# MoE expert loop: narrow experts interleaved with wide ones, with matching changes to expert order, prefetch points and PSUM banks

A Trainium2 kernel in Tile, reviewed for correctness before it was run.

## The reference

~~~python
import math
import jax, jax.numpy as jnp
from jax import lax
import numpy as np
D_MODEL = 1024
BATCH = 1
SEQ = 256
DEPTH = 2
CHUNK = 64
Q_BLOCK = 128
RMS_EPS = 1e-6
CONV_WIDTH = 4
MLA_HEADS = 4
MLA_NOPE = 128
MLA_ROPE = 64
MLA_V = 128
MLA_QK_DIM = MLA_NOPE + MLA_ROPE
MLA_Q_RANK = 512
MLA_KV_RANK = 256
MLA_WIDTH = MLA_HEADS * MLA_V
MLA_SCALE = MLA_QK_DIM ** -0.5
ROPE_THETA = 10000.0
LRU_WIDTH = 512
LRU_BLOCKS = 8
LRU_BLOCK = LRU_WIDTH // LRU_BLOCKS
LRU_C = 8.0
GDN_HEADS = 4
GDN_DK = 128
GDN_DV = 128
GDN_WIDTH = GDN_HEADS * GDN_DV
D_MIX = MLA_WIDTH + LRU_WIDTH + GDN_WIDTH
IN_WIDTHS = (MLA_Q_RANK, MLA_KV_RANK, MLA_ROPE, LRU_WIDTH, LRU_WIDTH, GDN_HEADS * GDN_DK, GDN_HEADS * GDN_DK, GDN_WIDTH, GDN_WIDTH, GDN_HEADS, GDN_HEADS)
D_IN = sum(IN_WIDTHS)
D_FF_DENSE = 2816
N_EXPERTS = 8
TOP_K = 2
D_FF_EXPERT = 3584
N_DENSE = (DEPTH + 1) // 2
N_MOE = DEPTH // 2
kernel_name = "hybrid_mla_rglru_gdn_moe_trunk"
def rmsnorm(x, gain):
    xf = x.astype(jnp.float32)
    y = xf * lax.rsqrt(jnp.mean(xf * xf, axis=-1, keepdims=True) + RMS_EPS)
    return (y * gain.astype(jnp.float32)).astype(x.dtype)
def l2norm(x):
    return x * lax.rsqrt(jnp.sum(x * x, axis=-1, keepdims=True) + RMS_EPS)
def causal_depthwise_conv(x, w):
    c = x.shape[-1]
    return lax.conv_general_dilated(x, w[:, None, :].astype(x.dtype), window_strides=(1,), padding=[(w.shape[0] - 1, 0)], dimension_numbers=('NWC', 'WIO', 'NWC'), feature_group_count=c)
def rope_tables(positions):
    inv_freq = ROPE_THETA ** (-jnp.arange(0, MLA_ROPE, 2, dtype=jnp.float32) / MLA_ROPE)
    ang = positions.astype(jnp.float32)[..., None] * inv_freq
    return jnp.cos(ang), jnp.sin(ang)
def apply_rope(x, cos, sin):
    half = x.shape[-1] // 2
    x1 = x[..., :half].astype(jnp.float32)
    x2 = x[..., half:].astype(jnp.float32)
    c = cos[:, :, None, :]
    s = sin[:, :, None, :]
    return jnp.concatenate([x1 * c - x2 * s, x2 * c + x1 * s], axis=-1).astype(x.dtype)
def chunk_causal_attention(q, k, v):
    b, s, h, dqk = q.shape
    n_blocks = s // Q_BLOCK
    q_blocks = jnp.moveaxis(q.reshape(b, n_blocks, Q_BLOCK, h, dqk), 1, 0)
    key_chunk = jnp.arange(s) // CHUNK
    def one_block(args):
        blk, q_blk = args
        scores = jnp.einsum('bqhd,bkhd->bhqk', q_blk, k, preferred_element_type=jnp.float32) * MLA_SCALE
        q_chunk = (blk * Q_BLOCK + jnp.arange(Q_BLOCK)) // CHUNK
        visible = q_chunk[:, None] >= key_chunk[None, :]
        probs = jax.nn.softmax(jnp.where(visible, scores, -jnp.inf), axis=-1)
        return jnp.einsum('bhqk,bkhd->bqhd', probs.astype(v.dtype), v)
    out = lax.map(one_block, (jnp.arange(n_blocks), q_blocks))
    return jnp.moveaxis(out, 0, 1).reshape(b, s, h, v.shape[-1])
def mla_mixer(c_q, c_kv, k_rope, cos, sin, q_norm, w_uq, kv_norm, w_ukv, q_head_norm, k_head_norm, out_norm):
    b, s, _ = c_q.shape
    q = (rmsnorm(c_q, q_norm) @ w_uq).reshape(b, s, MLA_HEADS, MLA_QK_DIM)
    kv = (rmsnorm(c_kv, kv_norm) @ w_ukv).reshape(b, s, MLA_HEADS, MLA_NOPE + MLA_V)
    k_nope, v = kv[..., :MLA_NOPE], kv[..., MLA_NOPE:]
    k_pe = jnp.broadcast_to(k_rope[:, :, None, :], (b, s, MLA_HEADS, MLA_ROPE))
    k = jnp.concatenate([k_nope, k_pe], axis=-1)
    q = rmsnorm(q, q_head_norm)
    k = rmsnorm(k, k_head_norm)
    q = jnp.concatenate([q[..., :MLA_NOPE], apply_rope(q[..., MLA_NOPE:], cos, sin)], axis=-1)
    k = jnp.concatenate([k[..., :MLA_NOPE], apply_rope(k[..., MLA_NOPE:], cos, sin)], axis=-1)
    o = chunk_causal_attention(q, k, v)
    return rmsnorm(o.reshape(b, s, MLA_WIDTH), out_norm)
def linear_recurrence(a, u):
    def combine(left, right):
        a_l, b_l = left
        a_r, b_r = right
        return a_l * a_r, a_r * b_l + b_r
    _, h = lax.associative_scan(combine, (a, u), axis=1)
    return h
def rglru_mixer(x_in, gate_in, conv_w, conv_b, w_a, b_a, w_x, b_x, lam, out_norm):
    b, s, _ = x_in.shape
    xc = (causal_depthwise_conv(x_in, conv_w) + conv_b).astype(jnp.float32)
    xg = xc.reshape(b, s, LRU_BLOCKS, LRU_BLOCK)
    r = jax.nn.sigmoid(jnp.einsum('bsgi,gij->bsgj', xg, w_a.astype(jnp.float32)).reshape(b, s, LRU_WIDTH) + b_a.astype(jnp.float32))
    i = jax.nn.sigmoid(jnp.einsum('bsgi,gij->bsgj', xg, w_x.astype(jnp.float32)).reshape(b, s, LRU_WIDTH) + b_x.astype(jnp.float32))
    log_a = -LRU_C * r * jax.nn.softplus(-lam.astype(jnp.float32))
    a = jnp.exp(log_a)
    u = jnp.sqrt(-jnp.expm1(2.0 * log_a)) * (i * xc)
    h = linear_recurrence(a, u)
    y = h * jax.nn.gelu(gate_in.astype(jnp.float32))
    return rmsnorm(y, out_norm).astype(x_in.dtype)
def chunk_gated_delta_rule(q, k, v, g, beta):
    b, s, h, dk = q.shape
    dv = v.shape[-1]
    nc = s // CHUNK
    def to_chunks(t):
        return jnp.moveaxis(t.reshape((b, nc, CHUNK) + t.shape[2:]), 3, 1)
    q, k, v, g, beta = map(to_chunks, (q * dk ** -0.5, k, v, g, beta))
    g = jnp.cumsum(g, axis=-1)
    idx = jnp.arange(CHUNK)
    causal = idx[:, None] >= idx[None, :]
    strict = idx[:, None] > idx[None, :]
    gdiff = g[..., :, None] - g[..., None, :]
    decay = jnp.where(causal, jnp.exp(jnp.where(causal, gdiff, 0.0)), 0.0)
    k_beta = k * beta[..., None]
    a_low = jnp.where(strict, jnp.einsum('bhncd,bhnsd->bhncs', k_beta, k) * decay, 0.0)
    rhs = jnp.concatenate([v * beta[..., None], k_beta * jnp.exp(g)[..., None]], axis=-1)
    sol = lax.linalg.triangular_solve(a_low, rhs, left_side=True, lower=True, unit_diagonal=True)
    u, w = sol[..., :dv], sol[..., dv:]
    attn_intra = jnp.einsum('bhncd,bhnsd->bhncs', q, k) * decay
    q_decayed = q * jnp.exp(g)[..., None]
    k_to_end = k * jnp.exp(g[..., -1:] - g)[..., None]
    chunk_decay = jnp.exp(g[..., -1])
    def step(state, inp):
        u_c, w_c, qd_c, att_c, ke_c, dec_c = inp
        v_new = u_c - jnp.einsum('bhcd,bhde->bhce', w_c, state)
        o_c = jnp.einsum('bhcd,bhde->bhce', qd_c, state) + jnp.einsum('bhcs,bhse->bhce', att_c, v_new)
        state = state * dec_c[..., None, None] + jnp.einsum('bhcd,bhce->bhde', ke_c, v_new)
        return state, o_c
    xs = tuple(jnp.moveaxis(t, 2, 0) for t in (u, w, q_decayed, attn_intra, k_to_end, chunk_decay))
    _, o = lax.scan(step, jnp.zeros((b, h, dk, dv), jnp.float32), xs)
    return jnp.transpose(jnp.moveaxis(o, 0, 2), (0, 2, 3, 1, 4)).reshape(b, s, h, dv)
def gdn_mixer(q_in, k_in, v_in, z_in, a_in, b_in, conv_w, a_log, dt_bias, out_norm):
    bsz, s, _ = q_in.shape
    qkv = jax.nn.silu(causal_depthwise_conv(jnp.concatenate([q_in, k_in, v_in], axis=-1), conv_w)).astype(jnp.float32)
    qd = GDN_HEADS * GDN_DK
    q = l2norm(qkv[..., :qd].reshape(bsz, s, GDN_HEADS, GDN_DK))
    k = l2norm(qkv[..., qd:2 * qd].reshape(bsz, s, GDN_HEADS, GDN_DK))
    v = qkv[..., 2 * qd:].reshape(bsz, s, GDN_HEADS, GDN_DV)
    beta = jax.nn.sigmoid(b_in.astype(jnp.float32))
    g = -jnp.exp(a_log.astype(jnp.float32)) * jax.nn.softplus(a_in.astype(jnp.float32) + dt_bias.astype(jnp.float32))
    o = chunk_gated_delta_rule(q, k, v, g, beta)
    z = z_in.astype(jnp.float32).reshape(bsz, s, GDN_HEADS, GDN_DV)
    o = rmsnorm(o, out_norm) * jax.nn.silu(z)
    return o.reshape(bsz, s, GDN_WIDTH).astype(q_in.dtype)
def swiglu(h, w_gate, w_up, w_down):
    return (jax.nn.silu(h @ w_gate) * (h @ w_up)) @ w_down
def moe_swiglu(h, router_w, w_gate, w_up, w_down):
    b, s, d = h.shape
    t = h.reshape(b * s, d)
    logits = (t @ router_w).astype(jnp.float32)
    top_val, top_idx = lax.top_k(logits, TOP_K)
    gates = jax.nn.softmax(top_val, axis=-1)
    combine = jnp.sum(jax.nn.one_hot(top_idx, N_EXPERTS, dtype=jnp.float32) * gates[..., None], axis=1)
    out = jnp.zeros_like(t)
    for e in range(N_EXPERTS):
        out = out + combine[:, e:e + 1].astype(t.dtype) * swiglu(t, w_gate[e], w_up[e], w_down[e])
    return out.reshape(b, s, d)
def setup_inputs(seed: int = 0) -> dict:
    key = jax.random.key(seed)
    ks = list(jax.random.split(key, 48))
    def nk():
        return ks.pop()
    def nrm(shape, scale):
        return scale * jax.random.normal(nk(), shape, jnp.float32)
    def gain(shape):
        return 1.0 + 0.02 * jax.random.normal(nk(), shape, jnp.float32)
    L = DEPTH
    x = jax.random.normal(nk(), (BATCH, SEQ, D_MODEL), jnp.float32)
    steps = jax.random.randint(nk(), (BATCH, SEQ), 1, 3, dtype=jnp.int32)
    offset = jax.random.randint(nk(), (BATCH, 1), 0, 4096, dtype=jnp.int32)
    positions = offset + jnp.cumsum(steps, axis=1, dtype=jnp.int32) - steps[:, :1]
    u_lam = jax.random.uniform(nk(), (L, LRU_WIDTH), jnp.float32, 0.9, 0.999)
    a0 = u_lam ** (1.0 / LRU_C)
    lru_lambda = jnp.log(a0) - jnp.log1p(-a0)
    dt = jnp.exp(jax.random.uniform(nk(), (L, GDN_HEADS), jnp.float32, math.log(1e-3), math.log(1e-1)))
    gdn_dt_bias = dt + jnp.log(-jnp.expm1(-dt))
    gdn_a_log = jnp.log(jax.random.uniform(nk(), (L, GDN_HEADS), jnp.float32, 1.0, 16.0))
    return {
        'x': x,
        'positions': positions,
        'mix_norm': gain((L, D_MODEL)),
        'w_in': nrm((L, D_MODEL, D_IN), D_MODEL ** -0.5),
        'mla_q_norm': gain((L, MLA_Q_RANK)),
        'mla_w_uq': nrm((L, MLA_Q_RANK, MLA_HEADS * MLA_QK_DIM), MLA_Q_RANK ** -0.5),
        'mla_kv_norm': gain((L, MLA_KV_RANK)),
        'mla_w_ukv': nrm((L, MLA_KV_RANK, MLA_HEADS * (MLA_NOPE + MLA_V)), MLA_KV_RANK ** -0.5),
        'mla_q_head_norm': gain((L, MLA_QK_DIM)),
        'mla_k_head_norm': gain((L, MLA_QK_DIM)),
        'mla_out_norm': gain((L, MLA_WIDTH)),
        'lru_conv_w': nrm((L, CONV_WIDTH, LRU_WIDTH), CONV_WIDTH ** -0.5),
        'lru_conv_b': nrm((L, LRU_WIDTH), 0.02),
        'lru_w_a': nrm((L, LRU_BLOCKS, LRU_BLOCK, LRU_BLOCK), LRU_BLOCK ** -0.5),
        'lru_b_a': nrm((L, LRU_WIDTH), 0.02),
        'lru_w_x': nrm((L, LRU_BLOCKS, LRU_BLOCK, LRU_BLOCK), LRU_BLOCK ** -0.5),
        'lru_b_x': nrm((L, LRU_WIDTH), 0.02),
        'lru_lambda': lru_lambda,
        'lru_out_norm': gain((L, LRU_WIDTH)),
        'gdn_conv_w': nrm((L, CONV_WIDTH, 2 * GDN_HEADS * GDN_DK + GDN_WIDTH), CONV_WIDTH ** -0.5),
        'gdn_a_log': gdn_a_log,
        'gdn_dt_bias': gdn_dt_bias,
        'gdn_out_norm': gain((L, GDN_DV)),
        'w_out': nrm((L, D_MIX, D_MODEL), D_MIX ** -0.5),
        'ffn_norm': gain((L, D_MODEL)),
        'dense_w_gate': nrm((N_DENSE, D_MODEL, D_FF_DENSE), D_MODEL ** -0.5),
        'dense_w_up': nrm((N_DENSE, D_MODEL, D_FF_DENSE), D_MODEL ** -0.5),
        'dense_w_down': nrm((N_DENSE, D_FF_DENSE, D_MODEL), D_FF_DENSE ** -0.5),
        'router_w': nrm((N_MOE, D_MODEL, N_EXPERTS), D_MODEL ** -0.5),
        'moe_w_gate': nrm((N_MOE, N_EXPERTS, D_MODEL, D_FF_EXPERT), D_MODEL ** -0.5),
        'moe_w_up': nrm((N_MOE, N_EXPERTS, D_MODEL, D_FF_EXPERT), D_MODEL ** -0.5),
        'moe_w_down': nrm((N_MOE, N_EXPERTS, D_FF_EXPERT, D_MODEL), D_FF_EXPERT ** -0.5),
    }
def reference(x, positions, mix_norm, w_in, mla_q_norm, mla_w_uq, mla_kv_norm, mla_w_ukv, mla_q_head_norm, mla_k_head_norm, mla_out_norm, lru_conv_w, lru_conv_b, lru_w_a, lru_b_a, lru_w_x, lru_b_x, lru_lambda, lru_out_norm, gdn_conv_w, gdn_a_log, gdn_dt_bias, gdn_out_norm, w_out, ffn_norm, dense_w_gate, dense_w_up, dense_w_down, router_w, moe_w_gate, moe_w_up, moe_w_down):
    cos, sin = rope_tables(positions)
    split_at = tuple(int(v) for v in np.cumsum(IN_WIDTHS)[:-1])
    for layer in range(DEPTH):
        h = rmsnorm(x, mix_norm[layer])
        (c_q, c_kv, k_rope, lru_x, lru_gate, g_q, g_k, g_v, g_z, g_a, g_b) = jnp.split(h @ w_in[layer], split_at, axis=-1)
        y_mla = mla_mixer(c_q, c_kv, k_rope, cos, sin, mla_q_norm[layer], mla_w_uq[layer], mla_kv_norm[layer], mla_w_ukv[layer], mla_q_head_norm[layer], mla_k_head_norm[layer], mla_out_norm[layer])
        y_lru = rglru_mixer(lru_x, lru_gate, lru_conv_w[layer], lru_conv_b[layer], lru_w_a[layer], lru_b_a[layer], lru_w_x[layer], lru_b_x[layer], lru_lambda[layer], lru_out_norm[layer])
        y_gdn = gdn_mixer(g_q, g_k, g_v, g_z, g_a, g_b, gdn_conv_w[layer], gdn_a_log[layer], gdn_dt_bias[layer], gdn_out_norm[layer])
        x = x + jnp.concatenate([y_mla, y_lru, y_gdn], axis=-1) @ w_out[layer]
        h = rmsnorm(x, ffn_norm[layer])
        if layer % 2 == 0:
            x = x + swiglu(h, dense_w_gate[layer // 2], dense_w_up[layer // 2], dense_w_down[layer // 2])
        else:
            x = x + moe_swiglu(h, router_w[layer // 2], moe_w_gate[layer // 2], moe_w_up[layer // 2], moe_w_down[layer // 2])
    return x
_drawn_inputs = setup_inputs
def setup_inputs(seed=0):
    import zlib
    import numpy as np
    out = dict(_drawn_inputs(seed))
    spreads = {}
    factors = {'mla_k_head_norm': 3.228, 'lru_b_a': 4.76, 'lru_b_x': 8.0}
    for name, (base, spread) in spreads.items():
        noise = np.random.default_rng([zlib.crc32(name.encode()), seed]).standard_normal(out[name].shape)
        drawn = base * np.exp(spread * noise) if base else spread * noise
        out[name] = __import__('jax').numpy.asarray(drawn.astype(out[name].dtype))
    for name, factor in factors.items():
        out[name] = (out[name] * factor).astype(out[name].dtype)
    return out
~~~

## The kernel before

This version passed the check below.

Parts that the change does not touch are left out, as marked.

~~~python
from contextlib import ExitStack
import numpy as np
import concourse.bass as bass
import concourse.tile as tile
from concourse import mybir
F32 = mybir.dt.float32
F32R = mybir.dt.float32r
BF16 = mybir.dt.bfloat16
I32 = mybir.dt.int32
AF = mybir.ActivationFunctionType
ALU = mybir.AluOpType
AX = mybir.AxisListType
PSUM = bass.MemoryType.PSUM
P = 128
D = 1024
S = 256
NT = S // P
KD = D // P
DEPTH = 2
EPS = 1e-6
NEG = -1.0e30
HEADS = 4
SCALE = 192.0 ** -0.5
DK_SCALE = 128.0 ** -0.5
FF = 2816
KF = FF // P
NE = 8
FE = 3584
NG = FE // 512
KE = FE // P
RAW = 5
RAW2 = 5
AHEAD = 1
FREE = 2
ON_ACT = {
# ... lines 36 to 38 left out
HEAD = ("q", "h", "h")
HLSEQ = "aaabaaa"
RP = 4
PLAN = {
    0: """
        stats! gdn_in stats stats gdn_in! gdn_in gdn_in! gdn_in! gdn_in! gdn_in gdn_in gdn_in gdn_in! gdn_in
        gdn_in gdn_in! gdn_in! gdn_in gdn_in prm misc gdn_in misc gdn_in gdn_in gdn gdn gdn gdn! gdn gdn!
        gdn! gdn gdn gdn setup lru_in gdn! gdn gdn gdn gdn gdn! gdn! gdn! lru_in gdn gdn lru_in lru_in! gdn!
        lru_in! gdn! lru_out lru_in! lru_in lru_out lru_in lru_out lru_out! gdn! lru_in gdn mla_in lru_out
        gdn! mla_in lru_out mla_in lru_out mla_in! mla_in mla_qkv! mla_in mla_qkv! mla_in! attn mla_qkv!
        mla_in mla_in! mla_qkv mla_qkv! mla_qkv! mla_qkv mla_qkv mla_qkv zgate mla_qkv! mla_qkv mla_qkv
        mla_qkv mla_qkv! mla_qkv attn attn attn! mla_qkv mla_qkv! attn! gdn_out! attn! attn attn zgate
        zgate! zgate! zgate wo1! attn! attn! wo1 attn! gdn_out! gdn_out! free wo1! attn! wo1 wo0 wo0 wo0!
        wo0 wo2 wo1 wo2 wo2! wo0 wo2 wo2
    """.split(),
    1: """
        gdn_in! stats stats gdn_in stats! gdn_in gdn_in! gdn_in gdn_in gdn_in! gdn_in! gdn_in gdn_in gdn_in!
        gdn_in gdn_in gdn_in gdn_in gdn_in gdn_in! gdn_in! prm! misc gdn_in lru_in misc gdn gdn gdn! gdn!
        lru_in gdn gdn gdn! gdn! gdn gdn! gdn! gdn lru_in gdn! gdn! gdn! lru_in gdn lru_in! gdn! gdn gdn gdn
        lru_in gdn gdn! lru_in gdn! gdn! gdn! lru_in lru_out lru_out! lru_out lru_in lru_out mla_in! mla_in!
        lru_out lru_out lru_out! mla_in attn! mla_in! mla_in mla_in! mla_qkv mla_in mla_qkv! mla_qkv! mla_in
        mla_in mla_qkv mla_qkv mla_qkv mla_qkv mla_qkv zgate mla_qkv! mla_qkv mla_qkv mla_qkv mla_qkv!
        mla_qkv! mla_qkv mla_qkv attn attn! attn attn! mla_qkv attn! zgate attn attn! zgate attn! attn zgate
        zgate wo1 attn gdn_out! wo1 gdn_out! gdn_out wo1 attn! wo1 wo0 wo0 wo0 wo0 wo2! wo2 wo1 wo2! free
        wo2 wo0 wo2
    """.split(),
}
HL2 = 3
HL = 3
LATE = 4
HP = P // 2
NARROW = 3
ORDER = (None, 0, 3, 4, 1, 5, 6, 2)
YB = 6
PRM = [
    ("mixg", 8), ("ffng", 8), ("qng", 4), ("kvng", 2), ("lcw", 16), ("lcb", 4), ("lba", 4), ("lbx", 4),
    ("log", 4), ("gcw", 48), ("gog", 1), ("qhn", 1), ("khn", 1), ("qhr", 64), ("khr", 64), ("alog", 4),
    ("dtb", 4), ("mog", 512), ("wa", 512), ("wx", 512),
]
CST = [
    ("ident", 128), ("tri", 128), ("suf", 128), ("neg", 128), ("lev", 5 * 32), ("id32", 32), ("iota", 128), ("ifreq", 32),
    ("before", 64), ("lam", 8), ("rw", 64),
]
def _offsets(spec):
    o, r = {}, 0
    for n, w in spec:
        o[n] = (r, w)
        r += w
    return o, r
PRM_OFF, NPRM = _offsets(PRM)
NPRM_A = PRM_OFF["mog"][0]
CST_OFF, NCST = _offsets(CST)
def body(tc, A, out, layers=DEPTH):
    nc = tc.nc
    V, SC, G, SY = nc.vector, nc.scalar, nc.gpsimd, nc.sync
    keep = tc.keep_in_program_order
    pinned = [False]
    class Ordered:
        def _emit(self, f, *a, **k):
            i = f(*a, **k)
# ... lines 99 to 106 left out
    T = Ordered()
# ... lines 108 to 112 left out
    def mk(pool, shape, dt, tag):
        return pool.tile(shape, dt, tag=tag, name=nm(tag))
    with top:
        cpool = top.enter_context(tc.tile_pool(name="cpool", bufs=1))
        rawp = top.enter_context(tc.tile_pool(name="rawp", bufs=RAW))
        hlp = top.enter_context(tc.tile_pool(name="hlp", bufs=HL))
        yp = top.enter_context(tc.tile_pool(name="yp", bufs=YB))
        small = top.enter_context(tc.tile_pool(name="small", bufs=2))
        xp = top.enter_context(tc.tile_pool(name="xp", bufs=1))
        psum = top.enter_context(ExitStack())
        pgd = psum.enter_context(tc.tile_pool(name="pgd", bufs=3, space=PSUM))
        ptp = psum.enter_context(tc.tile_pool(name="ptp", bufs=2, space=PSUM))
        pmm = psum.enter_context(tc.tile_pool(name="pmm", bufs=3, space=PSUM))
# ... lines 126 to 153 left out
        def rsqrt_into(dst, src, scale, eps):
            n = list(src.shape)
            V.tensor_scalar(dst, src, scale, eps, ALU.mult, ALU.add)
            G.tensor_tensor(out=dst, in0=dst, in1=mhalf[:, 0:1].to_broadcast(n) if len(n) == 2 else
                            mhalf[:, 0:1].unsqueeze(2).to_broadcast(n), op=ALU.pow)
        def softplus_into(dst, x, n):
# ... lines 160 to 178 left out
        def open_raw2():
            raw2 = top.enter_context(tc.tile_pool(name="raw2", bufs=RAW2))
            hl2.append(top.enter_context(tc.tile_pool(name="hl2", bufs=HL2)))
# ... lines 182 to 186 left out
        def ht_tile(tag):
            return gp[-1].tile([P, 512], F32R, tag=tag, name=nm(tag), bufs=2)
        def load(src, n=2048, halves=False):
            kind = head.pop(0) if head else "r"
            if kind != "r":
                if kind == "h":
                    bufs = [mk(hl2[0], [P, 1024], F32R, x) for x in "hl"]
                elif kind == "y":
                    bufs = [mk(yp, [P, 1024], F32R, "y") for _ in range(2)]
                else:
                    bufs = [ht_tile(x) for _ in range(2) for x in ("hth", "htl")]
                w = n // len(bufs)
                bufs = [b.bitcast(F32) for b in bufs]
                for q, b in enumerate(bufs):
                    SY.dma_start(b, src[:, w * q:w * q + w])
                m = len(bufs) // 2
                return [bufs[:m], bufs[m:]]
            pool, tag = raw_pools[rawi[0] % len(raw_pools)]
            rawi[0] += 1
            t = mk(pool, [P, 2048], F32, tag)
            if rawi[0] == 1 or halves:
# ... lines 208 to 210 left out
                SY.dma_start(t[:, n // 2:n], src[:, n // 2:])
            else:
                SY.dma_start(t[:, :n], src)
            return [[t[:, q:min(q + 1024, n)]] for q in range(0, n, 1024)]
        def split(pieces):
            n = sum(w.shape[1] for w in pieces)
            pool = hl_pools[hli[0] % len(hl_pools)]
            hli[0] += 1
            h = mk(pool, [P, 1024], F32R, "h")
            lo = mk(pool, [P, 1024], F32R, "l")
            at = 0
            for w in pieces:
                c = slice(at, at + w.shape[1])
                at += w.shape[1]
                SC.activation(h[:, c], w, AF.Copy)
                V.tensor_tensor(out=lo[:, c], in0=w, in1=h[:, c].bitcast(F32), op=ALU.subtract)
            return h[:, :n], lo[:, :n]
        def chunk(src, nk, cols, halves=False):
            parts = []
            for half in early.pop() if early else load(src, nk * cols, halves):
                h, lo = split(half)
                kn = h.shape[1] // cols
# ... lines 233 to 240 left out
        def proj_steps(parts, xh, xl, pool, tag):
            ps = mk(pool, [P, 2, S], F32, tag)
            n = len(parts)
            for k, (h, lo) in enumerate(parts):
                if k == n // 2:
                    yield
                for b in range(2):
                    hb, lb = h[:, b * P:(b + 1) * P], lo[:, b * P:(b + 1) * P]
                    T.matmul(ps[:, b], lhsT=hb, rhs=xh[:, k], start=k == 0 and b == 0, stop=False,
                             skip_group_check=True)
                    T.matmul(ps[:, b], lhsT=hb, rhs=xl[:, k], start=False, stop=False, skip_group_check=True)
# ... lines 252 to 265 left out
        def setup():
# ... lines 267 to 272 left out
            ang = small.tile([P, NT, 32], F32, tag="ang", name="ang", bufs=1)
# ... lines 274 to 280 left out
            k = small.tile([P, NT, 32], F32, tag="rk", name="rk", bufs=1)
# ... lines 282 to 286 left out
            cosa = small.tile([P, NT, 32], F32, tag="cosa", name="cosa", bufs=1)
# ... lines 288 to 310 left out
        def token_stats(sqv, nk, scale, rtok, rbc, ps_pool, ps_tag, to_sbuf=True):
            red = small.tile([P, S], F32, tag="red", name=nm("red"), bufs=1)
# ... lines 313 to 322 left out
            for t in range(NT):
                T.matmul(psb[:, t * P:(t + 1) * P], lhsT=rtok[:, t:t + 1].to_broadcast([P, P]), rhs=ident,
                         start=True, stop=True)
            if not to_sbuf:
                return psb[:, :S]
            SC.activation(rbc, psb[:, :S], AF.Copy)
# ... lines 329 to 331 left out
        def mixer(l):
            with ExitStack() as st:
                st_m = st.enter_context(ExitStack())
                mp = st_m.enter_context(tc.tile_pool(name=f"mix{l}", bufs=1))
                def b2k(shape=None, tag="g2k", dt=F32, bufs=8):
                    return mp.tile(shape or [P, 4, P], dt, tag=tag, name=nm(tag), bufs=bufs)
                def yhl(tag):
                    return mk(yp, [P, 1024], F32R, "y").rearrange("p (k t) -> p k t", k=4)
                def m4k(tag="m4k", dt=F32, shape=None, bufs=9):
                    return mp.tile(shape or [P, 4, S], dt, tag=tag, name=nm(tag), bufs=bufs)
                def on_act(site):
                    return site in ON_ACT[l]
                def copy(site, dst, src, scale=None):
                    if on_act(site):
                        SC.activation(dst, src, AF.Copy, scale=1.0 if scale is None else scale)
                    elif scale is None:
                        V.tensor_copy(dst, src)
                    else:
                        V.tensor_scalar_mul(dst, src, scale)
                def by_head(site, dst, src, factor):
                    if on_act(site):
                        for h in range(HEADS):
                            SC.activation(dst[:, h], src[:, h], AF.Copy, scale=factor[:, h:h + 1])
                    else:
                        V.tensor_tensor(out=dst, in0=src, in1=bc(factor, list(dst.shape), 2), op=ALU.mult)
                def head_squares(site, dst, sq, src):
                    if on_act(site):
                        for h in range(HEADS):
                            SC.activation(sq[:, h], src[:, h], AF.Square, accum_out=dst[:, h:h + 1])
                    else:
                        SC.activation(sq, src, AF.Square)
                        V.tensor_reduce(out=dst, in_=sq, axis=AX.X, op=ALU.add)
# ... lines 364 to 378 left out
                def conv4(cb, co, wname, blk0, bias=None):
                    w = R(l, wname)
                    for b in range(2):
                        c0 = (blk0 + b) * 4
                        SC.activation(co[:, b], cb[:, b, 0:S], AF.Identity, scale=w[:, c0:c0 + 1],
                                      bias=0.0 if bias is None else bias[:, blk0 + b:blk0 + b + 1])
                        for j in range(1, 4):
                            V.scalar_tensor_tensor(co[:, b], cb[:, b, j:j + S], w[:, c0 + j:c0 + j + 1],
# ... lines 387 to 431 left out
                def gdn_in():
# ... lines 433 to 437 left out
                    for i in range(6):
                        ps = yield from w_in(i)
                        cb = mp.tile([P, 2, S + 3], F32, tag="cb", name=nm("cb"), bufs=2)
# ... lines 441 to 444 left out
                        if i < 4:
# ... lines 446 to 451 left out
                            sums(i, sq)
                        else:
                            t = b2k([P, 2, S], "v2k", bufs=2)
                            SC.activation(t, co, AF.Silu)
# ... lines 456 to 458 left out
                def gdn():
# ... lines 460 to 501 left out
                    AA = [aad[:, 0], aad[:, 1], aao]
# ... lines 503 to 514 left out
                    NS = NT * HEADS
# ... lines 516 to 518 left out
                    def nbm(m):
                        t = mp.tile([P, NS, 32], F32, tag="nbm", name=nm("nbm"), bufs=2)
# ... lines 521 to 527 left out
                    def small_t(tag, dt=F32):
                        return mp.tile([P, NS, 32], dt, tag=tag, name=nm(tag), bufs=1)
# ... lines 530 to 722 left out
                def mla_qkv():
# ... lines 724 to 783 left out
                    for t in range(NT):
# ... lines 785 to 795 left out
                        s2 = small.tile([P, 64], F32, tag="s2k", name=nm("s2k"), bufs=1)
# ... lines 797 to 902 left out
                def advance(name, whole):
# ... lines 904 to 908 left out
                    if name in ("prm", "setup"):
                        if name not in gens and (name != "setup" or l == 0):
                            gens[name] = None
                            stages[name]()
                        return
                    if name not in gens:
                        gens[name] = stages[name]()
                    g = gens[name]
                    while g is not None:
                        try:
                            next(g)
                        except StopIteration:
                            g = gens[name] = None
                        if not whole:
                            break
                for name in PLAN[l]:
                    pinned[0] = name.endswith("!")
                    advance(name.rstrip("*!"), name.endswith("*"))
                pinned[0] = False
                assert all(g is None for g in gens.values()), [n for n, g in gens.items() if g is not None]
        def dense(l):
            with ExitStack() as st:
                fp = st.enter_context(tc.tile_pool(name=f"ffn{l}", bufs=1))
# ... lines 932 to 937 left out
                def gate(f, ps):
                    g1 = fp.tile([P, S], F32, tag="g1", name=nm("g1"), bufs=2)
                    V.tensor_tensor(out=g1, in0=ps[:, 0], in1=rbc, op=ALU.mult)
                    sg = fp.tile([P, S], F32, tag="sg", name=nm("sg"), bufs=2)
                    SC.activation(sg, g1, AF.Silu)
                    G.tensor_tensor(out=sg, in0=sg, in1=rbc, op=ALU.mult)
                    hd = fp.tile([P, S], F32, tag="hd", name=nm("hd"), bufs=2)
# ... lines 945 to 951 left out
                        stats = norm_stats(rbc, rtok, ptp, "tp")
                    if f < 3:
                        pinned[0] = f > 0
                        next(stats, None)
                    if f > 1:
                        while waiting:
                            gate(*waiting.pop(0))
                if l + 1 < layers:
                    load_prm(l + 1)
                for dp in range(4):
                    pd = [mk(pool, [P, S], F32, tag) for pool, tag in wide]
                    for k0 in range(0, KF, 8):
                        kn = min(8, KF - k0)
                        parts = chunk(A["ddn"][dp][:, k0 * 256:(k0 + kn) * 256], kn, 256)
                        for b in range(2):
                            for k in range(kn):
                                h, lo = parts[k]
                                mm3(pd[b], (h[:, b * P:(b + 1) * P], lo[:, b * P:(b + 1) * P]),
                                    (hh[:, k0 + k], hl[:, k0 + k]), k0 + k == 0, k0 + k == KF - 1)
                    for b in range(2):
                        d = 2 * dp + b
                        V.tensor_tensor(out=xT[:, d], in0=pd[b], in1=xT[:, d], op=ALU.add)
        def moe(l):
            psum.close()
            with ExitStack() as st:
                ep = st.enter_context(tc.tile_pool(name="moe", bufs=1))
                ptp = st.enter_context(tc.tile_pool(name="ptpe", bufs=2, space=PSUM))
                pgu = st.enter_context(tc.tile_pool(name="pgu", bufs=4, space=PSUM))
                pyp = st.enter_context(tc.tile_pool(name="pye", bufs=1, space=PSUM))
                rtok = mk(ep, [P, NT], F32, "ertok")
                acc = mk(ep, [P, NT, D], F32, "acc")
                xth, xtl = (x.rearrange("p k t -> p (k t)").rearrange("p (t d) -> p t d", t=NT) for x in x_split())
                posm = mk(ep, [P, NT, NE], F32, "posm")
                comb = mk(ep, [P, NT, NE], F32, "comb")
                cnt = mk(ep, [P, 1], I32, "cnt")
                gain = mk(ep, [P, KD], F32, "gain")
                V.tensor_copy(gain, R(l, "ffng"))
                rwg = mk(ep, [P, KD, NE], F32, "rwg")
                V.tensor_tensor(out=rwg, in0=C("rw").rearrange("p (k e) -> p k e", k=KD), in1=bc(gain, [P, KD, NE], 2),
                                op=ALU.mult)
                idr = mk(ep, [P, P], F32R, "idr")
                V.tensor_copy(idr, ident)
                tri_b = mk(ep, [P, P], BF16, "tri_b")
                ones_b = mk(ep, [P, P], BF16, "ones_b")
                V.tensor_copy(tri_b, C("tri"))
                V.tensor_copy(ones_b, ones)
                gather_last, hold = [], []
                def gather(group, first=None):
                    n = len(group)
                    per = 4 // n
                    oh = mk(ep, [P, NT, n, P], F32R, "oh")
                    ohT = ep.tile([P, n, S], F32R, tag="ohT", name=nm("ohT"), bufs=2)
                    rs = ep.tile([P, n], F32, tag="rs", name=nm("rs"), bufs=2)
                    for t in range(NT):
                        for j, (slot, narrow) in enumerate(group):
                            if narrow:
                                oh_last = V.tensor_scalar(
                                    oh[:, t, j].rearrange("p (a c) -> p a c", a=2),
                                    C("iota")[:, :HP].unsqueeze(1).to_broadcast([P, 2, HP]), slot(t), None, ALU.is_equal)
                            else:
                                oh_last = V.tensor_scalar(oh[:, t, j], C("iota"), slot(t), None, ALU.is_equal)
                    xe = []
                    for _, narrow in group:
                        dts = [F32] if narrow else [F32R, F32R]
                        xe.append([mk(yp, [P, 1024], dt, "y").rearrange("p (k c) -> p k c", k=KD) for dt in dts])
                    if first:
# ... lines 1018 to 1030 left out
                    for kp in range(KD // per):
                        pg = mk(*((pyp, [P, per, n, P], F32, f"py{kp}") if first else (ptp, [P, per, n, P], F32, "tp")))
                        for k in range(per):
                            kk = per * kp + k
# ... lines 1035 to 1057 left out
                for k in range(KD):
                    for t in range(NT):
                        lg_last = T.matmul(plog[:, t], lhsT=xT[:, k, t * P:(t + 1) * P], rhs=rwg[:, k],
                                           start=k == 0 and t == 0, stop=k == KD - 1, skip_group_check=True)
                lg = mk(ep, [P, NT, NE], F32, "lgt")
                V.tensor_copy(lg, plog)
                sh = [P, NT, NE, NE]
                lj = lg.unsqueeze(2).to_broadcast(sh)
                li = lg.unsqueeze(3).to_broadcast(sh)
                gt = mk(ep, sh, F32, "gt")
                eq = mk(ep, sh, F32, "eq")
                rank = mk(ep, [P, NT, NE], F32, "rank")
                sel = mk(ep, [P, NT, NE], BF16, "sel")
                V.tensor_tensor(out=eq, in0=lj, in1=li, op=ALU.is_equal)
                V.tensor_tensor(out=gt, in0=lj, in1=li, op=ALU.is_gt)
                V.tensor_tensor(out=eq, in0=eq, in1=C("before").rearrange("p (i j) -> p i j", i=NE)
                                .unsqueeze(1).to_broadcast(sh), op=ALU.mult)
# ... lines 1075 to 1080 left out
                T.matmul(ppos[:, 1], lhsT=tri_b, rhs=sel[:, 1], start=False, stop=True)
                def by_rows(hf, t):
                    pg = mk(pgu, [P, 512], F32, "gu")
                    for k in range(4):
                        T.transpose(pg[:, k * P:(k + 1) * P], xT[:, 4 * hf + k, t * P:(t + 1) * P], ident)
                    cs = slice(512 * hf, 512 * hf + 512)
                    SC.activation(xth[:, t, cs], pg, AF.Copy)
                    V.tensor_tensor(out=xtl[:, t, cs], in0=pg, in1=xth[:, t, cs].bitcast(F32), op=ALU.subtract)
# ... lines 1089 to 1092 left out
                def more_rows():
                    with tc.issue_after(lg_last.ins):
                        for hf, t in ((0, 1), (1, 0), (1, 1)):
                            by_rows(hf, t)
                def late():
                    ssq = mk(ep, [P, NT, 2], F32, "ssq")
                    junk = mk(ep, [P, 512], F32, "junk")
                    for t in range(NT):
                        for hf in range(2):
                            SC.activation(junk, acc[:, t, 512 * hf:512 * hf + 512], AF.Square,
                                          accum_out=ssq[:, t, hf:hf + 1])
                    V.tensor_tensor(out=rtok, in0=ssq[:, :, 0], in1=ssq[:, :, 1], op=ALU.add)
                    rsqrt_into(rtok, rtok, 1.0 / D, EPS)
# ... lines 1106 to 1128 left out
                NO = NE - 1
# ... lines 1130 to 1168 left out
                def place(i):
                    if not i:
                        return lambda t: posm[:, t, 0:1], lambda t: comb[:, t, 0:1], None
                    o = ORDER[i]
                    return lambda t: poss[:, t, o:o + 1], lambda t: combs[:, t, o:o + 1], o
                first0, rest0 = gather([(place(0)[0], False)], more_rows)
# ... lines 1175 to 1181 left out
                def experts(again):
                    with ExitStack() as s3:
                        raw_pools[:] = [(p, t) for _, p, t in ring2]
                        head[:] = () if again else HEAD
                        hl_pools[:] = [hlp if x == "a" else hl2[0] for x in HLSEQ * (not again)] + [hlp, hl2[0]] * 1000
                        hli[0] = 0
                        gp.append(s3.enter_context(tc.tile_pool(name=f"exp{int(again)}", bufs=1)))
                        def is_narrow(i):
                            return not again and i > 0 and ORDER[i] < NARROW
                        slots = [place(i)[0] for i in range(NE)]
                        if again:
                            left = mk(gp[-1], [P, NE, NT], F32, "left")
                            for i in range(NE):
                                skip = HP if i and ORDER[i] < NARROW else P
                                for t in range(NT):
                                    V.tensor_scalar_add(left[:, i, t:t + 1], slots[i](t), -float(skip))
                            slots = [lambda t, i=i: left[:, i, t:t + 1] for i in range(NE)]
                        def gate_up(i, mid):
                            xe, _, rs = routed[i]
                            sg = gp[-1].tile([P, 512], F32, tag="esg", name=nm("esg"), bufs=2)
                            if is_narrow(i):
                                ps = mk(pgu, [P, 512], F32, "gu")
                                for m in range(2):
                                    for hf in range(2):
                                        parts = take()
                                        for k in range(4):
                                            kk = 4 * hf + k
                                            for b in range(2):
                                                T.matmul(ps[HP * b:HP * b + HP, 256 * m:256 * m + 256],
# ... lines 1211 to 1219 left out
                            for m in range(2):
                                ps.append(mk(pgu, [P, 512], F32, "gu"))
                                for hf in range(2):
                                    parts = take()
                                    for k in range(4):
                                        kk = 4 * hf + k
                                        mm3(ps[m], (xe[0][:, kk], xe[1][:, kk]), parts[k], kk == 0, kk == KD - 1)
                                if m == 0:
# ... lines 1228 to 1231 left out
                        def turn(i, sg):
                            n = 2 if is_narrow(i) else 4
                            pt = mk(ptp, [P, n, P], F32, "tp")
                            for k in range(n):
                                T.transpose(pt[:, k], sg[:, k * P:(k + 1) * P], ident)
                            if is_narrow(i):
                                ht = gp[-1].tile([P, n, P], F32, tag="hth", name=nm("htn"), bufs=2)
                                keep(SC.activation(ht, pt, AF.Copy))
                                return ht,
                            hth, htl = (ht_tile(x).rearrange("p (k c) -> p k c", k=4) for x in ("hth", "htl"))
                            keep(SC.activation(hth, pt, AF.Copy))
                            keep(V.tensor_tensor(out=htl, in0=pt, in1=hth.bitcast(F32), op=ALU.subtract))
                            return hth, htl
                        def down(i, gi, ht, py, mid=None):
                            for c in range(2):
                                if c and mid:
                                    mid()
                                parts = take()
                                for k in range(2):
                                    f = 2 * c + k
                                    first, last = gi == 0 and f == 0, gi == NG - 1 and f == 3
                                    for hf in range(2):
                                        cs = slice(512 * hf, 512 * hf + 512)
                                        if is_narrow(i):
                                            T.matmul(py[0][HP * hf:HP * hf + HP],
                                                     lhsT=ht[0][:, f % 2, HP * (f // 2):HP * (f // 2) + HP],
                                                     rhs=parts[k][:, cs], start=first, stop=last)
                                        else:
                                            h, lo = parts[k]
                                            mm3(py[hf], (ht[0][:, f], ht[1][:, f]), (h[:, cs], lo[:, cs]), first, last)
                        def combine(i, py):
                            ohT = routed[i][1]
                            narrow = is_narrow(i)
                            gates = place(i)[1]
                            yh = mk(hl2[0], [P, 1024], F32R, "h")
                            yl = mk(hl2[0], [P, 1024], F32R, "l")
                            for hf in range(2):
                                cs = slice(512 * hf, 512 * hf + 512)
                                rows = slice(HP * hf, HP * hf + HP) if narrow else slice(0, P)
                                ys = slice(0, 512) if narrow else cs
                                if not (narrow and hf):
                                    SC.activation(yh[:, ys], py[hf], AF.Copy)
                                    V.tensor_tensor(out=yl[:, ys], in0=py[hf], in1=yh[:, ys].bitcast(F32),
                                                    op=ALU.subtract)
                                for t in range(NT):
                                    pc = mk(ptp, [P, 512], F32, "tp")
                                    for q, yy in enumerate((yh, yl)):
                                        T.matmul(pc, lhsT=ohT[rows, t * P:(t + 1) * P], rhs=yy[rows, ys],
                                                 start=q == 0, stop=q == 1)
                                    V.scalar_tensor_tensor(acc[:, t, cs], pc, gates(t), acc[:, t, cs],
                                                           ALU.mult, ALU.add)
                                    if i == NE - 1:
                                        SY.dma_start(out[t * P:(t + 1) * P, cs], acc[:, t, cs])
                        def fetch(group):
                            got, rest = gather([(slots[i], is_narrow(i)) for i in group])
                            rest()
                            return got
                        routed = fetch([0]) if again else list(first0)
                        work = [(i, gi) for i in range(NE) for gi in range(NG)]
                        specs = []
                        def weights(name, i, *at):
                            if not i:
                                return A[name][(0, *at)]
                            return A[name][(bass.ds(number[ORDER[i]], 1), *at)].rearrange("o p c -> (o p) c")
                        for w, before in zip(work + [None], [None] + work):
                            if w:
                                specs += [("mgu", w[0], (w[1], m, hf), 4, 512) for m in range(2) for hf in range(2)]
                            if before:
                                specs += [("mdn", before[0], (2 * before[1] + c,), 2, 1024) for c in range(2)]
                        ready, taken = [], [0]
                        def fresh(name, i, at, nk, cols):
                            halves = not specs
                            if is_narrow(i):
                                got = []
                                for half in load(weights(name, i, *at), nk * cols, halves):
                                    for t in half:
                                        got += [t[:, c:c + cols] for c in range(0, t.shape[1], cols)]
                                return got
                            return chunk(weights(name, i, *at), nk, cols, halves)
                        def take():
                            while specs and len(ready) <= AHEAD:
                                with ExitStack() as held:
                                    if not again and taken[0] == LATE:
                                        finish()
                                    if not again and FREE <= taken[0] < 3:
                                        for ins in hold:
                                            held.enter_context(tc.issue_after(ins.ins))
                                    ready.append(fresh(*specs.pop(0)))
                                taken[0] += 1
                            return ready.pop(0)
                        last, py, ht = None, None, []
                        for i, gi in work + [(None, None)]:
                            cur, ht = ht, []
                            def mid():
                                if last is not None:
                                    cur.extend(turn(last[0], last[2]))
                            if i is not None:
                                if gi == 1 and i % 2 == 0 and i + 1 < NE:
                                    routed += fetch([x for x in (i + 1, i + 2) if x < NE])
                                sg = gate_up(i, mid)
                            if last is not None:
                                li, lgi = last[:2]
                                if lgi == 0:
                                    py = [mk(pyp, [P, 512], F32, f"py{hf}") for hf in range(1 if is_narrow(li) else 2)]
                                down(li, lgi, cur, py, (lambda: ht.extend(turn(i, sg))) if (i, gi) == work[-1] else None)
                                if lgi == NG - 1:
                                    combine(li, py)
                            last = (i, gi, sg)
                number = []
                experts(False)
                rv = nc.values_load(cnt[0:1, 0:1], min_val=0, max_val=S)
                with tc.If(rv > 0):
                    experts(True)
        for l in range(layers):
            mixer(l)
            if l % 2 == 0:
                dense(l)
            else:
                moe(l)
def layout(inp):
    f = {k: np.asarray(v) for k, v in inp.items()}
    c = np.ascontiguousarray
    L = DEPTH
    a = {}
    a["xT"] = c(f["x"][0].T.reshape(KD, P, S).transpose(1, 0, 2))
    a["pos"] = c(f["positions"][0].reshape(NT, P).T)
    def cols(v, n):
        return v.reshape(n, P).T
    def row(v):
        return np.broadcast_to(v.reshape(1, -1), (P, v.size))
    prm = np.zeros((L, P, NPRM), np.float32)
# ... lines 1363 to 1432 left out
    a["ddn"] = c(f["dense_w_down"][0].reshape(KF, P, 4, 256).transpose(2, 1, 0, 3)).reshape(4, P, KF * 256)
    gu = np.stack([f["moe_w_gate"][0], f["moe_w_up"][0]], 0).reshape(2, NE, 2, 4, P, NG, 512)
    a["mgu"] = c(gu.transpose(1, 5, 0, 2, 4, 3, 6)).reshape(NE, NG, 2, 2, P, 2048)
    a["mdn"] = c(f["moe_w_down"][0].reshape(NE, KE // 2, 2, P, D).transpose(0, 1, 3, 2, 4)).reshape(
        NE, KE // 2, P, 2048)
    return a
def kernel(**inputs):
# ... lines 1440 to 1444 left out
    for n, v in arrays.items():
        aps[n] = nc.dram_tensor(n, v.shape, mybir.dt.from_np(v.dtype), kind="ExternalInput").ap()
    out = nc.dram_tensor("out", (S, D), F32, kind="ExternalOutput").ap()
# ... lines 1448 to 1452 left out
~~~

## The change

The change spreads the 21 narrow-expert work items evenly among the 35 wide ones, so that the cheaper narrow steps alternate with the dense three-matmul wide steps instead of running as whole experts. To do this, a narrow expert accumulates in its own PSUM bank `py2` while a wide expert holds `py0` and `py1`; the bank comes from `pgu`, which drops from four to three. `ORDER` is rearranged so that experts 1, 3 and 5 are narrow and each gather group of two holds one narrow and one wide expert. The last gather is delayed to group 5 of expert 6, and the output store follows whichever expert ends the work list.

~~~diff
--- before.py
+++ after.py
@@ -67,9 +67,10 @@
 HL = 3
 LATE = 4
 HP = P // 2
 NARROW = 3
-ORDER = (None, 0, 3, 4, 1, 5, 6, 2)
+LEAD = 2
+ORDER = (None, 0, 3, 1, 4, 2, 5, 6)
 YB = 6
 PRM = [
     ("mixg", 8), ("ffng", 8), ("qng", 4), ("kvng", 2), ("lcw", 16), ("lcb", 4), ("lba", 4), ("lbx", 4),
     ("log", 4), ("gcw", 48), ("gog", 1), ("qhn", 1), ("khn", 1), ("qhr", 64), ("khr", 64), ("alog", 4),
@@ -975,9 +976,9 @@
             psum.close()
             with ExitStack() as st:
                 ep = st.enter_context(tc.tile_pool(name="moe", bufs=1))
                 ptp = st.enter_context(tc.tile_pool(name="ptpe", bufs=2, space=PSUM))
-                pgu = st.enter_context(tc.tile_pool(name="pgu", bufs=4, space=PSUM))
+                pgu = st.enter_context(tc.tile_pool(name="pgu", bufs=3, space=PSUM))
                 pyp = st.enter_context(tc.tile_pool(name="pye", bufs=1, space=PSUM))
                 rtok = mk(ep, [P, NT], F32, "ertok")
                 acc = mk(ep, [P, NT, D], F32, "acc")
                 xth, xtl = (x.rearrange("p k t -> p (k t)").rearrange("p (t d) -> p t d", t=NT) for x in x_split())
@@ -1279,16 +1280,20 @@
                                         T.matmul(pc, lhsT=ohT[rows, t * P:(t + 1) * P], rhs=yy[rows, ys],
                                                  start=q == 0, stop=q == 1)
                                     V.scalar_tensor_tensor(acc[:, t, cs], pc, gates(t), acc[:, t, cs],
                                                            ALU.mult, ALU.add)
-                                    if i == NE - 1:
+                                    if i == work[-1][0]:
                                         SY.dma_start(out[t * P:(t + 1) * P, cs], acc[:, t, cs])
                         def fetch(group):
                             got, rest = gather([(slots[i], is_narrow(i)) for i in group])
                             rest()
                             return got
                         routed = fetch([0]) if again else list(first0)
-                        work = [(i, gi) for i in range(NE) for gi in range(NG)]
+                        work = [(i, gi) for i in range(NE) for gi in range(NG) if not is_narrow(i)]
+                        thin = [(i, gi) for i in range(NE) for gi in range(NG) if is_narrow(i)]
+                        at = [LEAD + (j + 1) * (len(work) - LEAD) // len(thin) for j in range(len(thin))]
+                        for j in reversed(range(len(thin))):
+                            work.insert(at[j], thin[j])
                         specs = []
                         def weights(name, i, *at):
                             if not i:
                                 return A[name][(0, *at)]
@@ -1318,22 +1323,24 @@
                                             held.enter_context(tc.issue_after(ins.ins))
                                     ready.append(fresh(*specs.pop(0)))
                                 taken[0] += 1
                             return ready.pop(0)
-                        last, py, ht = None, None, []
+                        last, pys, ht = None, {}, []
                         for i, gi in work + [(None, None)]:
                             cur, ht = ht, []
                             def mid():
                                 if last is not None:
                                     cur.extend(turn(last[0], last[2]))
                             if i is not None:
-                                if gi == 1 and i % 2 == 0 and i + 1 < NE:
+                                if i % 2 == 0 and gi == (5 if i + 2 == NE else 1):
                                     routed += fetch([x for x in (i + 1, i + 2) if x < NE])
                                 sg = gate_up(i, mid)
                             if last is not None:
                                 li, lgi = last[:2]
                                 if lgi == 0:
-                                    py = [mk(pyp, [P, 512], F32, f"py{hf}") for hf in range(1 if is_narrow(li) else 2)]
+                                    pys[li] = [mk(pyp, [P, 512], F32, x)
+                                               for x in (("py2",) if is_narrow(li) else ("py0", "py1"))]
+                                py = pys[li]
                                 down(li, lgi, cur, py, (lambda: ht.extend(turn(i, sg))) if (i, gi) == work[-1] else None)
                                 if lgi == NG - 1:
                                     combine(li, py)
                             last = (i, gi, sg)
~~~

## The check

The check is the build for the chip, then a run in the instruction-level simulator with its race detector on. The run must end, and the outputs must be finite and agree with the reference within bounds. The ways it can end:

A. it passes
B. a data race: two accesses to the same memory (SBUF, PSUM or DRAM) that nothing orders, a PSUM bank conflict among them
C. a semaphore race: a wait that different increments can meet, or an increment or clear that is not ordered with a wait and can change what the wait sees
D. deadlock or hang: instructions wait on each other for ever, whether the build finds the cycle, the simulator stops, or the run times out
E. NaN or inf turns up in an output or on the way
F. wrong values: finite, but they differ from the reference by more than the check allows
G. a read of memory that was never written or still holds another tile's data, or an access out of bounds
H. the build refuses the kernel: no space, an operand or instruction that the hardware rules do not allow, or a check of the builder such as low-precision accumulation
I. the chip stops the program with an error

## The review, before the run

**The new sequence.** `is_narrow` now holds for i = 1, 3, 5, so `work` starts with 35 wide items (experts 0, 2, 4, 6, 7), written w0 to w34. `thin` has 21 items, T0 to T20. `at[j]` is 2 + (j+1)*33//21: 3, 5, 6, 8, 9, 11, 13, 14, 16, … 33, 35. These values are distinct and inserted from the back, so each index refers to the original list. T6 = (1,6) lands before w13, T7 before w14, T13 = (3,6) before w24, T14 before w25, and T20 = (5,6) ends the list.

**`ohT` and `rs` (two slots, one tile per gather group).** `ohT` lives until `combine` of every expert in its group, so this is the tightest lifetime.
- Group [3,4] is fetched at w8 = (2,1). `combine(0)` ran in iteration w7, so the slot of [0] is free.
- Group [5,6] is fetched at w15 = (4,1). `combine(1)` ran in iteration w13 and `combine(2)` in T7.
- Group [7] is fetched at w26 = (6,5). `combine(4)` ran at w21 and `combine(3)` at w24. A fetch at w22 = (6,1) would have found expert 3 still open; `gi == (5 if i + 2 == NE else 1)` avoids this.

**`y` tiles (six slots).** A narrow expert takes one and a wide one takes two.
- After [1,2]: 2+1+2 = 5.
- After [3,4]: expert 0 is finished, so 1+2+1+2 = 6.
- After [5,6]: experts 1 and 2 are finished, so 1+2+1+2 = 6.
- After [7]: 1+2+2 = 5.

The `again` pass peaks at six, as before.

**PSUM.** The banks are 2 (`tp`) + 3 (`gu`) + 3 (`py0`, `py1`, `py2`) = 8, which is all the Trainium skill's PSUM page gives. The first gather uses only `py0` and `py1`, since KD//per = 2.
- Wide accumulators follow one another: `pys[2]` is created after `combine(0)`, and `pys[7]` after `combine(6)` in T16.
- Narrow ones do too: `pys[3]` is created in iteration w14 after `combine(1)` in w13, and `pys[5]` in w25 after `combine(3)` in w24.
- Open narrow and wide sums are in separate banks, so one group's start flag cannot clear the other's written-bits.

**`gu` with three slots.** A wide `gate_up` has two tiles live and a narrow one has one, so the main loop fits. The doubtful place is `finish()`, called in the fourth `take` of the first `gate_up`, when two `gu` tiles may be live. Its body and the router's PSUM allocations are not shown. If that code held two `gu` tiles at once, three slots would not suffice. The visible `by_rows` holds one tile at a time and evacuates it immediately.

**Weight stream.** `specs` is built from the final `work`: four `mgu` entries, then two `mdn` entries for the previous item. That matches the takes in `gate_up(i)` and `down(last)`. The first 16 entries are unchanged, so `HEAD`, `HLSEQ`, `FREE` and `LATE` see the same prefix. The first load indexed by `number` is entry 16, after `finish()` at 4. After the first chunks, which `HLSEQ` places, every wide chunk still takes one `h`/`l` pair from each pool; with `yh`/`yl` in `combine`, two of three slots are live. Narrow chunks hold raw tiles for at most two takes, as before.

**`sg`, `hth`, `htl`.** At most two items are open. The last step turns (5,6) inside `down` of (7,6), which uses two `hth` slots.

**Routing and output.** `ORDER` still permutes 0 to 6. `routed` grows in index order, and each expert is fetched before its first use. `combine(7)` runs in iteration T20 and `combine(5)` after it, so the store under `i == work[-1][0]` sees the full sum for all four tiles. In `again`, `thin` is empty, no division by zero is evaluated, and expert 7 stores.

**Numerics.** Only the order of additions into `acc` changes.

**Least trust.** The reduced `pgu` against the unshown router and `finish()` code. A lesser doubt is register pressure from two experts' dynamic weight addresses being interleaved.

Chances: A 83%, B 1%, C 1%, D 7%, E 0.5%, F 2%, G 1%, H 4%, I 0.5%.

Forecast: A

## The result

The version passed the check. It also gave the right result on a Trainium2 chip.

## An earlier try

An earlier version of this change deadlocked:

~~~text
DeadlockException: Deadlock detected!
Tile ohT_2099_12093 (needed by I-12152, InstActivation from kernel.py::1050) is waiting for a slot of tag 'ohT' of pool 'moe' (bufs=2); all of that tag's slots are held by ohT_1458_9267, ohT_1766_10622.
Tile tp_2119_12203 (needed by I-12204, InstMatmult from kernel.py::99) is waiting for a slot of tag 'tp' of pool 'ptpe' (bufs=2); all of that tag's slots are held by tp_2105_12149, tp_2106_12153.
Tile rs_2100_12094 (needed by I-12156, InstTensorCopy from kernel.py::1056) is waiting for a slot of tag 'rs' of pool 'moe' (bufs=2); all of that tag's slots are held by rs_1459_9268, rs_1767_10623.
Tile esg_2134_12267 (needed by I-12367, InstActivation from kernel.py::1230) is waiting for a slot of tag 'esg' of pool 'exp0' (bufs=2); all of that tag's slots are held by esg_2073_11985, esg_2107_12157.
Tile h_2180_12468 (needed by I-12470, InstActivation from kernel.py::226) is waiting for a slot of tag 'h' of pool 'hl2' (bufs=3); all of that tag's slots are held by h_2156_12347, h_2161_12371, h_2175_12448.
[cut]
~~~

From that version to this one:

~~~diff
--- before.py
+++ after.py
@@ -1325,19 +1325,19 @@
                                 taken[0] += 1
                             return ready.pop(0)
                         last, pys, ht = None, {}, []
                         for i, gi in work + [(None, None)]:
                             cur, ht = ht, []
                             def mid():
                                 if last is not None:
                                     cur.extend(turn(last[0], last[2]))
                             if i is not None:
-                                if gi == 1 and i % 2 == 0 and i + 1 < NE:
+                                if i % 2 == 0 and gi == (5 if i + 2 == NE else 1):
                                     routed += fetch([x for x in (i + 1, i + 2) if x < NE])
                                 sg = gate_up(i, mid)
                             if last is not None:
                                 li, lgi = last[:2]
                                 if lgi == 0:
                                     pys[li] = [mk(pyp, [P, 512], F32, x)
                                                for x in (("py2",) if is_narrow(li) else ("py0", "py1"))]
                                 py = pys[li]
                                 down(li, lgi, cur, py, (lambda: ht.extend(turn(i, sg))) if (i, gi) == work[-1] else None)
~~~

## Which parts matter

Each of these was run through the same check:

- the change without its part at lines 979 to 979 (from `pgu = st.enter_context(tc.tile_pool(name="pgu", bufs=4, space=PSUM))`) of the kernel before: was refused by the build ("ValueError: Not enough space for pool "pye" with 6 kb per partition, max_allocated=0 in MemoryType.PSUM. There was 2 banks left /   Pool allocated at kernel.py:981 /   line 1456, in kernel: body(tc, aps, out)")
- the change without its part at lines 1283 to 1283 (from `if i == NE - 1:`) of the kernel before: gave wrong values ("output 0 (1, 256, 1024): relative error 7.475e-02 (under 2e-2 is asked for); farthest at (0, 206, 108): -0.4946523904800415 for -2.2584214210510254")

## Why

**Slots of `ohT` and `rs`: the place that broke once.** `gather` takes one `ohT` and one `rs` per group, each with `bufs=2`. A group's `ohT` is read by `combine` of every expert in the group, so its slot is free only after the later of those combines.

In the new order, `work` runs (0..6 of each wide expert as w0 to w34): …, T12, w22, w23, T13, w24, T14, w25, w26, …. T13 is (3,6), and each trip runs `down` and `combine` for the previous item, so `combine(3)` comes in trip w24.

The earlier try fetched [7] at `gi == 1`, in w22 = (6,1). The fetch stands at the head of w22, ahead of `combine(3)` in code order. The two `ohT` slots then belong to [3,4] and [5,6]. Expert 3 is still open, and so are 5 and 6. The only line between the two versions changes the fetch for i = 6 alone, so the waiting `ohT` is that of [7].

The wait becomes a cycle through `tp`. The message has an activation waiting to write the new `ohT` and a copy waiting to write the new `rs`, while both `tp` slots are held. The adjacent numbers suggest that those two `tp` tiles are the gather's own, waiting to be emptied into `ohT` and `rs`; lines 1050 and 1056 are left out, so this is an inference. The later `combine(3)` also needs `tp` for `pc`, so it cannot run and free the slot for which the earlier gather waits.

`gi == (5 if i + 2 == NE else 1)` moves that fetch to w26. By then `combine(4)` (w21) and `combine(3)` (w24) lie earlier in the code, and [3,4] is free. Expert 7 is first used in w28. By the same count gi = 3 would still precede `combine(3)` within w24, and gi = 4 is the earliest group whose fetch comes after it; neither was run. The other fetches have room: [3,4] at w8 follows `combine(0)` in w7, and [5,6] at w15 follows `combine(1)` in w13 and `combine(2)` in T7.

**PSUM banks.** Two experts' sums are now open together, so three accumulator banks are needed: `py0`, `py1`, `py2`. With `bufs=3` for `pgu` the count is 2 + 3 + 3 = 8. Left at four, the build refused: "pye" wants 6 kb and "2 banks" were left. The pass shows that three `gu` slots suffice, the unshown `finish()` included. Separate tags also keep a narrow group's `start` out of a wide group's bank. The Trainium skill's PSUM page says a second first-matmul flag in one bank and quadrant makes the other group overwrite its partial sum. Sharing a bank was not run.

**The output store.** The list ends w34 = (7,6), T20 = (5,6). `combine(7)` runs in trip T20 and `combine(5)` in the closing `(None, None)` trip. With `if i == NE - 1` the rows leave before expert 5 is added. That run gave wrong values, relative error 7.475e-02, rather than a race. `if i == work[-1][0]` stores after the last addition in both passes.

**The first narrow item.** `LEAD = 2` puts T0 before w3, after the fetch of [1,2] in w1. By count, LEAD = 0 would put T0 before w1, ahead of that fetch (not run).

**Not settled.** The old `ORDER` and other values of `LEAD` were not run with this loop. The wrong values of the run with `if i == NE - 1` indicate that its inputs did not take the `experts(True)` branch: there expert 7 comes last in `work` and `acc` already holds expert 5, so that pass would have stored the full sum. No run shown is therefore known to exercise that pass.

## On a chip

This version also gave the right result on a Trainium2 chip, so the simulator's pass was borne out there for that run. The check's race detector counts PSUM bank conflicts; the chip run tried the same accesses in the chip's own timing, where the Trainium skill's PSUM page says that two engines in one bank and quadrant at once raise an error rather than stall. Nothing shown tells how often the chip run was repeated or whether it took the second pass.

## The review in hindsight

The review was right, and lifetime counting decided it. It ranked `ohT` as "the tightest lifetime", placed each `combine` in its trip, and wrote that "A fetch at w22 = (6,1) would have found expert 3 still open". That is the deadlock of the earlier try, and the condition with `gi == 5` is the line that removes it.

Two more steps were borne out by runs. The bank sum "2 (`tp`) + 3 (`gu`) + 3" = 8 matches the build's refusal with four `gu` banks. "`combine(7)` runs in iteration T20 and `combine(5)` after it" explains the wrong values when the store stays tied to `NE - 1`.

It gave least trust to three `gu` slots against `finish()` and the router code, which are left out above. That was a fair place for doubt, and the pass closed it.

## What to carry to other kernels

When a loop is reordered so that several items are open together, recount for every shared tag where the last reader of each holder stands in code order, and check that it precedes the first write of the tile that is to take its slot. A prefetch that was safe in the old order can come ahead of the reader that frees its slot, and its wait can then close a cycle, which the build reports as a deadlock, as it did here.

A step that has to come after all the items, such as the output store, must follow the last item of the new order and not the last index; here the old test stored rows before the final addition. Each extra accumulator tile that fills a bank and stays open needs a PSUM bank of its own, and the eight banks must be added up over all PSUM pools that are open at the same time.
